# A change to a kernel

A Trainium2 kernel in Tile for eight cores. Each change is traced through the code before it is run; then its result is given, and at the end why.

## The inputs

From the reference program:

~~~python
D_MODEL = 1024
BATCH = 1
SEQ = 128
DEPTH = 2
DEC_BATCH = 1
DEC_SEQ = 256
PAST_LEN = 128
GRID_W = 64
N_ATTN_LAYERS = (DEPTH + 1) // 2
N_FOURIER_LAYERS = DEPTH // 2
HEAD_DIM = 64
ATTN_WIDTH = D_MODEL // 2
N_HEADS = ATTN_WIDTH // HEAD_DIM
N_KV_HEADS = N_HEADS // 4
KV_GROUPS = N_HEADS // N_KV_HEADS
KV_WIDTH = N_KV_HEADS * HEAD_DIM
WINDOW = 128
Q_BLOCK = 128
POOL_WINDOWS = (2, 4, 8, 16)
POOL_GROUPS = len(POOL_WINDOWS)
POOL_WIDTH = D_MODEL // 2
POOL_GROUP_DIM = POOL_WIDTH // POOL_GROUPS
MIX_IN_A = ATTN_WIDTH + 2 * KV_WIDTH + POOL_WIDTH
MIX_OUT_A = ATTN_WIDTH + POOL_WIDTH
FOURIER_GROUPS = 4
FOURIER_WIDTH = D_MODEL
FOURIER_GROUP_DIM = FOURIER_WIDTH // FOURIER_GROUPS
N_EXPERT_GROUPS = 4
EXPERTS_PER_GROUP = 4
N_EXPERTS = N_EXPERT_GROUPS * EXPERTS_PER_GROUP
TOP_K = 2
D_EXPERT = D_MODEL // 2
ROPE_THETA = 10000.0
EPS = 1e-6
NEG = -1e30
kernel_name = "hybrid_dit_window_pool_fourier_hmoe_step"
~~~

The reference program's inputs, by name, type and shape, before any split over the cores:

~~~text
x_prompt: bfloat16 [1, 128, 1024]
x_sample: bfloat16 [1, 256, 1024]
cache_k: bfloat16 [1, 1, 128, 2, 64]
cache_v: bfloat16 [1, 1, 128, 2, 64]
c: bfloat16 [1, 1024]
c_ctx: bfloat16 [1024]
ada_w: bfloat16 [2, 1024, 6144]
ada_b: bfloat16 [2, 6144]
norm_mix: bfloat16 [2, 1024]
norm_ffn: bfloat16 [2, 1024]
a_w_in: bfloat16 [1, 1024, 1280]
a_q_norm: bfloat16 [1, 64]
a_k_norm: bfloat16 [1, 64]
a_sink: bfloat16 [1, 8]
pool_w: bfloat16 [1, 4, 128, 128]
pool_scale: bfloat16 [1, 512]
a_w_out: bfloat16 [1, 1024, 1024]
f_w_in: bfloat16 [1, 1024, 1024]
f_w_out: bfloat16 [1, 1024, 1024]
router_g_w: bfloat16 [2, 1024, 4]
router_g_b: bfloat16 [2, 4]
router_e_w: bfloat16 [2, 1024, 16]
router_e_b: bfloat16 [2, 16]
moe_w1: bfloat16 [2, 16, 1024, 512]
moe_w3: bfloat16 [2, 16, 1024, 512]
moe_w2: bfloat16 [2, 16, 512, 1024]
~~~

## The kernel

This version passes the check below.

~~~python
import numpy as np
from contextlib import ExitStack
import ml_dtypes
import concourse.bass as bass
from concourse import mybir
from concourse.kernels.custom_comms import mesh
F32 = mybir.dt.float32
BF = mybir.dt.bfloat16
FH = mybir.dt.float16
ALU = mybir.AluOpType
ACT = mybir.ActivationFunctionType
AX = mybir.AxisListType
G8 = [list(range(8))]
CAP = 96
EIGHT = ("core_a", "core_b", "hbm")
def input_shard_spec():
    return {
        "c": (None, EIGHT),
        "c_ctx": (EIGHT,),
        "ada_w": (None, EIGHT, None),
        "cache_k": (None, None, None, "core_a", None),
        "cache_v": (None, None, None, "core_a", None),
        "a_sink": (None, EIGHT),
        "pool_w": (None, ("core_a", "core_b"), None, "hbm"),
        "pool_scale": (None, EIGHT),
        "f_w_in": (None, None, ("core_a", "core_b")),
        "moe_w1": (None, EIGHT, None, None),
        "moe_w3": (None, EIGHT, None, None),
        "moe_w2": (None, EIGHT, None, None),
    }
def _constants():
    f = {}
    bf, fh = ml_dtypes.bfloat16, np.float16
    eye = np.eye(128, dtype=np.float32)
    t = np.arange(256)
    band = np.where(np.abs(t[:, None] - t[None, :]) <= 128, 0.0, -1e30)
    band = band.reshape(2, 128, 256).transpose(1, 0, 2).reshape(128, 512)
    blk2 = np.zeros((128, 2), np.float32)
    blk2[:64, 0] = 1
    blk2[64:, 1] = 1
    f["kb"] = np.concatenate([eye, band, blk2], 1).astype(bf)
    fr = 10000.0 ** (-np.arange(16, dtype=np.float64) / 16)
    cos = np.zeros((128, 256))
    sin = np.zeros((128, 256))
    rot = np.zeros((128, 128))
    for p in range(128):
        d = p % 64
        pos = (t // 64) if d < 32 else (t % 64)
        i = d % 32
        a = pos * fr[i % 16]
        cos[p], sin[p] = np.cos(a), np.sin(a)
        if i < 16:
            rot[p + 16, p] = -1.0
        else:
            rot[p - 16, p] = 1.0
    f["rope"] = np.stack([cos, sin], 1).astype(np.float32)
    tri = (np.arange(128)[:, None] < np.arange(128)[None, :]).astype(np.float32)
    iota = np.tile(1000.0 + np.arange(128), (128, 1))
    f["kh"] = np.concatenate([eye, tri + 1000 * eye, iota, rot], 1).astype(fh)
    pool = []
    for w in (2, 4, 8, 16):
        def mat(T):
            n = np.arange(T)
            lo = np.clip(n - w // 2, 0, T)
            hi = np.clip(n + w // 2, 0, T)
            m = ((n[None, :] >= lo[:, None]) & (n[None, :] < hi[:, None])) / (hi - lo)[:, None]
            return (m - np.eye(T)).T
        ms = mat(256).reshape(2, 128, 256).transpose(1, 0, 2).reshape(128, 512)
        pool.append(np.concatenate([mat(128), ms], 1))
    f["pool"] = np.stack(pool).astype(fh)
    n = np.arange(256)
    an = 2 * np.pi * (np.outer(n, n) % 256) / 256
    cc, sc = np.cos(an) / 16, np.sin(an) / 16
    ch = []
    for h in range(2):
        m = np.concatenate([cc[:, h * 128 : h * 128 + 128], sc[:, h * 128 : h * 128 + 128]], 1)
        ch.append(m.reshape(2, 128, 256).transpose(1, 0, 2).reshape(128, 512))
    f["chan"] = np.stack(ch).astype(fh)
    a1 = 2 * np.pi * (np.outer(n[:128], n[:128]) % 128) / 128
    r1 = 1 / np.sqrt(128.0)
    pr = np.concatenate([np.cos(a1) * r1, -np.sin(a1) * r1], 1)
    sm = np.stack([cc, -sc], 0).reshape(2, 2, 128, 256).transpose(2, 0, 1, 3).reshape(128, 1024)
    f["dft"] = np.concatenate([pr, sm], 1).astype(fh)
    return f
def kernel(tc, ins, outs):
    nc = tc.nc
    C = {k: nc.inline_tensor(v, name="cst_" + k) for k, v in _constants().items()}
    pid = nc.sync.partition_id()
    with ExitStack() as st:
        sb = st.enter_context(tc.sbuf_pool(name="sb", bufs=1))
        wp = st.enter_context(tc.sbuf_pool(name="wp", bufs=2))
        ps = st.enter_context(tc.psum_pool(name="ps", bufs=7))
        psw = st.enter_context(tc.psum_pool(name="psw", bufs=1))
        st.enter_context(tc.manual_schedule(engines={mybir.EngineType.SP, mybir.EngineType.PE, mybir.EngineType.Pool}))
        _body(nc, tc, ins, outs, C, pid, sb, wp, ps, psw, st)
def _body(nc, tc, ins, outs, C, pid, sb, wp, ps, psw, st):
    V, S, P, T = nc.vector, nc.scalar, nc.gpsimd, nc.tensor
    dma = nc.sync.dma_start
    I32 = mybir.dt.int32
    early_cm = tc.sbuf_pool(name="early", bufs=1)
    scratch = [early_cm.__enter__()]
    def t_(name, shape, dt=F32, tag=None):
        return sb.tile(shape, dt, name=name, tag=tag or name)
    def e_(name, shape, dt=F32, tag=None):
        return scratch[0].tile(shape, dt, name=name, tag=tag or name)
    def w_(name, shape, dt=F32):
        return wp.tile(shape, dt, name=name)
    def bank(shape, dt=F32):
        return ps.tile(shape, dt, name="bk")
    def mm(out, lhsT, rhs, start=True, stop=True):
        T.matmul(out, lhsT, rhs, start=start, stop=stop)
    queue = []
    def after(i, j):
        tc.add_manual_dep(i.ins, j.ins.name, mybir.DependencyInfo(mybir.DependencyClass.Sync, mybir.DependencyReason.DATA), reason="pace")
    def bulk(out, in_):
        i = dma(out=out, in_=in_)
        if len(queue) >= 2:
            after(i, queue[-2])
        queue.append(i)
        return i
    xc = {"n": 0}
    def open_exchanges(outs_):
        if xc.get("cm"):
            xc["cm"].__exit__(None, None, None)
        xc["cm"] = tc.collective(replica_groups=G8, shared_outs=outs_, sems=len(outs_))
        xc["cc"] = xc["cm"].__enter__()
        xc["n"] = 0
    def bcast(out, in_, **kw):
        cc, sem = xc["cc"], xc["cc"].sems[xc["n"]]
        xc["n"] += 1
        cc.remote_dma_broadcast_einops(out, in_, remote_sem=sem, **kw)
        cc.wait_inc(sem, 16, acquire=[out])
    mhalf = t_("mhalf", [128, 8])
    P.memset(mhalf[:], -0.5)
    def rsq(out, in_, scale, shape, nm):
        m = t_("rq" + nm, shape)
        V.tensor_scalar(m[:], in_, scale, 1e-6, ALU.mult, ALU.add)
        n = 1
        for d in shape[1:]:
            n *= d
        P.tensor_tensor(out, m[:], mhalf[0 : shape[0], 0:n], ALU.pow)
    wm = t_("wm", [128, 512], FH)
    V.memset(wm[:], 0.0)
    wmb = psw.tile([128, 512], F32, name="wmb")
    def keep_warm(n):
        for _ in range(n):
            mm(wmb[:], wm[:, 0:128], wm[:])
    shr = t_("shr", [128, 1024], FH)
    strm = t_("strm", [128, 3, 128], FH)
    ones1 = t_("ones1", [128, 1], BF)
    onesh = t_("onesh", [128, 128], FH)
    one1 = t_("one1", [1, 48])
    rb = {"Gw": t_("Gw", [128, 3, 2, 128], FH), "acts": [t_("act%d" % e, [128, 4, 128], FH) for e in range(2)]}
    P.memset(shr[:], 0.0)
    P.memset(strm[:], 0.0)
    P.memset(strm[:, 0, 0:1], 1.0)
    P.memset(strm[:, 1:3, 1:2], 1.0)
    P.memset(ones1[:], 1.0)
    P.memset(onesh[:], 1.0)
    P.memset(one1[:], 1.0)
    P.memset(rb["Gw"][:], 0.0)
    for e in range(2):
        P.memset(rb["acts"][e][:], 0.0)
    mr = {(l, g): t_("mr%d%s" % (l, g), [128, 8, n]) for l, g, n in ((0, "a", 32), (0, "b", 64), (1, "c", 32), (1, "d", 64))}
    orecv = t_("orecv", [128, 8, 48], FH)
    frecv = t_("frecv", [128, 8, 48], FH)
    rall = t_("rall", [128, 3])
    kvall = t_("kvall", [128, 8, 128], BF)
    open_exchanges([mr[0, "a"][:], mr[0, "b"][:], orecv[:], kvall[:]])
    warm = t_("warm", [128, 2])
    V.memset(warm[:], 0.0)
    S.activation(warm[:], warm[:], ACT.Tanh)
    cT = t_("cT", [128, 2], BF)
    dma(out=cT[:, 0:1], in_=ins["c_ctx"][:].rearrange("(p a) -> p a", a=1))
    dma(out=cT[:, 1:2], in_=ins["c"][0].rearrange("(p a) -> p a", a=1))
    ada = {}
    ada[0, 0] = t_("ada00", [128, 3072], BF, "w1_10")
    ada[0, 1] = t_("ada01", [128, 3072], BF, "w3_10")
    dma(out=ada[0, 0][:, 0:2048], in_=ins["ada_w"][0, :, 0:2048])
    xt = e_("xt", [128, 3, 1024], BF)
    xs = ins["x_sample"][0].rearrange("(a p) d -> p a d", p=128)
    dma(out=xt[:, 1, :], in_=xs[:, 0])
    dma(out=xt[:, 2, :], in_=xs[:, 1])
    dma(out=xt[:, 0, :], in_=ins["x_prompt"][0])
    kh = t_("kh", [128, 512], FH)
    dma(out=kh[:], in_=C["kh"][:])
    idh, tri, iota, rot = (kh[:, 128 * i : 128 * i + 128] for i in range(4))
    rows = e_("rows", [128, 128], BF)
    dma(out=rows[0:96, :], in_=ins["ada_b"].rearrange("l (c p) -> (l c) p", p=128))
    dma(out=rows[96:112, :], in_=ins["norm_mix"].rearrange("l (c p) -> (l c) p", p=128))
    dma(out=rows[112:128, :], in_=ins["norm_ffn"].rearrange("l (c p) -> (l c) p", p=128))
    kb = t_("kb", [128, 642], BF)
    dma(out=kb[:], in_=C["kb"][:])
    idb, band, blk2 = kb[:, 0:128], kb[:, 128:640].rearrange("p (a b) -> p a b", a=2), kb[:, 640:642]
    win = ins["a_w_in"][0].rearrange("(k p) n -> p k n", p=128)
    wqk = e_("wqk", [128, 8, 128], BF)
    wvu = e_("wvu", [128, 8, 192], BF)
    wfirst = dma(out=wqk[:, :, 0:64], in_=win[:, :, bass.ds(pid * 64, 64)])
    dma(out=wqk[:, :, 64:128], in_=win[:, :, bass.ds((pid // 4) * 64 + 512, 64)])
    dma(out=wvu[:, :, 0:64], in_=win[:, :, bass.ds((pid // 4) * 64 + 640, 64)])
    dma(out=wvu[:, :, 64:192], in_=win[:, :, bass.ds((pid // 2) * 128 + 768, 128)])
    gq = t_("gq", [128, 1], BF)
    dma(out=gq[0:64, :], in_=ins["a_q_norm"][0].rearrange("(p a) -> p a", a=1))
    dma(out=gq[64:128, :], in_=ins["a_k_norm"][0].rearrange("(p a) -> p a", a=1))
    rope = e_("rope", [128, 2, 256])
    dma(out=rope[:], in_=C["rope"][:])
    for i in range(2):
        bulk(ada[0, 1][:, 1536 * i : 1536 * i + 1536], ins["ada_w"][0, :, 3072 + 1536 * i : 4608 + 1536 * i])
    dma(out=ada[0, 0][:, 2048:3072], in_=ins["ada_w"][0, :, 2048:3072])
    sink = t_("sink", [128, 1], BF)
    dma(out=sink[:], in_=ins["a_sink"][0:1, 0:1].to_broadcast([128, 1]))
    ckv = e_("ckv", [128, 2, 64], BF)
    dma(out=ckv[:, 0, :], in_=ins["cache_k"][0, 0, :, 0, :])
    dma(out=ckv[:, 1, :], in_=ins["cache_v"][0, 0, :, 0, :])
    poolm = e_("poolm", [128, 640], FH)
    dma(out=poolm[:], in_=C["pool"][bass.ds(pid // 2, 1)].rearrange("a p n -> (a p) n"))
    pw = e_("pw", [128, 64], BF)
    dma(out=pw[:], in_=ins["pool_w"][0, 0])
    osc = t_("osc", [128, 1], BF)
    V.memset(osc[0:64, :], 1.0)
    dma(out=osc[64:128, :], in_=ins["pool_scale"][0].rearrange("(p a) -> p a", a=1))
    xo = e_("xo", [48, 1024], BF)
    dma(out=xo[0:16, :], in_=ins["x_prompt"][0, bass.ds(pid * 16, 16), :])
    dma(out=xo[16:32, :], in_=ins["x_sample"][0, bass.ds(pid * 16, 16), :])
    dma(out=xo[32:48, :], in_=ins["x_sample"][0, bass.ds(pid * 16 + 128, 16), :])
    wr = [t_("wr%d" % l, [128, 8, 20], BF) for l in range(2)]
    br = [t_("br%d" % l, [1, 20], BF) for l in range(2)]
    def load_router(l):
        dma(out=wr[l][:, :, 0:4], in_=ins["router_g_w"][l].rearrange("(k p) n -> p k n", p=128))
        dma(out=wr[l][:, :, 4:20], in_=ins["router_e_w"][l].rearrange("(k p) n -> p k n", p=128))
        dma(out=br[l][:, 0:4], in_=ins["router_g_b"][l : l + 1])
        dma(out=br[l][:, 4:20], in_=ins["router_e_b"][l : l + 1])
    load_router(0)
    fwi = t_("fwi", [128, 8, 256], BF)
    bulk(fwi[:], ins["f_w_in"][0].rearrange("(k p) n -> p k n", p=128))
    chan = t_("chan", [128, 2, 256], FH)
    dma(out=chan[:], in_=C["chan"][bass.ds(pid % 2, 1)].rearrange("a p (c n) -> (a p) c n", c=2))
    fT = t_("fT", [128, 2, 1024], BF)
    wout = t_("wout", [128, 8, 1024], BF)
    for i in range(2):
        for h in range(2):
            bulk(wout[64 * i : 64 * i + 64, 4 * h : 4 * h + 4], ins["a_w_out"][0, 512 * i + 256 * h : 512 * i + 256 * h + 256].rearrange("(r p) n -> p r n", p=64))
    W1, W3, W2 = {}, {}, {}
    def load_w13(l, e):
        g = "%d%d" % {(1, 0): (0, 0), (1, 1): (1, 0)}.get((l, e), (l, e))
        W1[l, e] = t_("w1_%d%d" % (l, e), [128, 8, 512], BF, "w1_" + g)
        W3[l, e] = t_("w3_%d%d" % (l, e), [128, 8, 512], BF, "w3_" + g)
        for W, nm in ((W1, "moe_w1"), (W3, "moe_w3")):
            for h in range(2):
                bulk(W[l, e][:, 4 * h : 4 * h + 4, :], ins[nm][l, e, 512 * h : 512 * h + 512].rearrange("(k p) n -> p k n", p=128))
    def load_w2(l, e):
        g = "%d%d" % {(1, 0): (0, 0), (1, 1): (1, 0)}.get((l, e), (l, e))
        W2[l, e] = t_("w2_%d%d" % (l, e), [128, 4, 1024], BF, "w2_" + g)
        for h in range(2):
            bulk(W2[l, e][:, 2 * h : 2 * h + 2, :], ins["moe_w2"][l, e, 256 * h : 256 * h + 256].rearrange("(k p) n -> p k n", p=128))
    load_w13(0, 0)
    sl = t_("sl", [128, 2])
    th0 = t_("th0", [128, 2])
    sc = t_("sc", [128, 4], FH)
    S.activation(th0[:], cT[:], ACT.Tanh, scale=0.5)
    V.tensor_scalar(sl[:], cT[:], 0.5, None, ALU.mult)
    V.scalar_tensor_tensor(sl[:], th0[:], 1.0, sl[:], ALU.add, ALU.mult)
    V.tensor_copy(sc[:, 0:2], sl[:])
    V.tensor_tensor(sc[:, 2:4], sl[:], sc[:, 0:2], ALU.subtract)
    M = [t_("M%d" % l, [128, 48, 2]) for l in range(2)]
    rowT = t_("rowT", [128, 128])
    pend = {}
    def mods_mm(l, c0, n, tag):
        a = bank([128, n, 4])
        for i in range(n):
            q = (c0 + i) % 24
            w = ada[l, (c0 + i) // 24][:, q * 128 : q * 128 + 128]
            mm(a[:, i, :], w, sc[:])
        lo = t_("ml" + tag, [128, n, 2])
        snd = t_("ms" + tag, [128, n, 2])
        rcv = mr[l, tag]
        S.copy(lo[:], a[:, :, 2:4])
        return V.tensor_tensor(snd[:], a[:, :, 0:2], lo[:], ALU.add), rcv, snd
    def mods_send(l, c0, n, tag, done=None):
        i, rcv, snd = done or mods_mm(l, c0, n, tag)
        bcast(rcv[:], snd[:].rearrange("p n c -> p (n c)"), repeat="R p f -> S p R f")
        pend[tag] = (l, c0, n, rcv)
        return i
    def mods_recv(tag):
        l, c0, n, rcv = pend[tag]
        m = M[l][:, c0 : c0 + n, :]
        V.tensor_reduce(m.rearrange("p n c -> p (n c)"), rcv[:].rearrange("p r f -> p f r"), AX.X, ALU.add)
        V.tensor_tensor(m, m, rowT[:, 48 * l + c0 : 48 * l + c0 + n].unsqueeze(2).to_broadcast([128, n, 2]), ALU.add)
    def gs_of(l, v, row0, nm):
        g = t_(nm, [128, 8, 2])
        V.scalar_tensor_tensor(g[:], M[l][:, v * 8 : v * 8 + 8, :], 1.0, rowT[:, row0 : row0 + 8].unsqueeze(2).to_broadcast([128, 8, 2]), ALU.add, ALU.mult)
        return g
    def expand(src, nm, tag=None):
        e = t_(nm, [128, 8, 48], F32, tag)
        P.tensor_copy(e[:, :, 0:16], src[:, :, 0:1].to_broadcast([128, 8, 16]))
        P.tensor_copy(e[:, :, 16:48], src[:, :, 1:2].to_broadcast([128, 8, 32]))
        return e
    snd_a = mods_send(0, 0, 16, "a")
    after(wfirst, snd_a)
    keep_warm(7)
    rps = bank([128, 128], BF)
    T.transpose(rps[:], rows[:], idb)
    S.copy(rowT[:], rps[:])
    keep_warm(3)
    ssx = t_("ssx", [128, 3])
    junk = e_("junk", [128, 1024], BF, "h0")
    junk2 = e_("junk2", [128, 1024], BF)
    rsx = t_("rsx", [128, 3])
    xn = e_("xn", [128, 3, 1024], FH)
    xnT = e_("xnT", [128, 8, 384], FH)
    for i in (1, 2, 0):
        if i == 2:
            V.scalar_tensor_tensor(junk2[:], xt[:, i, :], 1.0, xt[:, i, :], ALU.mult, ALU.mult, accum_out=ssx[:, i : i + 1])
        else:
            S.activation(junk[:], xt[:, i, :], ACT.Square, accum_out=ssx[:, i : i + 1])
        rsq(rsx[:, i : i + 1], ssx[:, i : i + 1], 1.0 / 1024, [128, 1], "x%d" % i)
        V.tensor_scalar(xn[:, i, :], xt[:, i, :], rsx[:, i : i + 1], None, ALU.mult)
        b = bank([128, 8, 128], FH)
        for k in range(8):
            T.transpose(b[:, k, :], xn[:, i, k * 128 : k * 128 + 128], idh)
        S.copy(xnT[:, 0:4, i * 128 : i * 128 + 128], b[:, 0:4])
        V.tensor_copy(xnT[:, 4:8, i * 128 : i * 128 + 128], b[:, 4:8])
    idf = t_("idf", [128, 128])
    P.tensor_copy(idf[:], idh)
    gf = t_("gf", [128, 1])
    P.tensor_scalar(gf[0:64, :], gq[0:64, :], 0.125, None, ALU.mult)
    P.tensor_copy(gf[64:128, :], gq[64:128, :])
    mods_recv("a")
    gs0 = gs_of(0, 1, 96, "gs0")
    h0 = e_("h0", [128, 8, 384], FH)
    for k in range(8):
        for c, a, b in ((0, 0, 128), (1, 128, 384)):
            o, i_, g, m = h0[:, k, a:b], xnT[:, k, a:b], gs0[:, k, c : c + 1], M[0][:, k, c : c + 1]
            if c == 0 and k % 2:
                P.tensor_scalar(o, i_, g, m, ALU.mult, ALU.add)
            elif c == 1 and k % 2:
                S.activation(o, i_, ACT.Identity, scale=g, bias=m)
            else:
                V.tensor_scalar(o, i_, g, m, ALU.mult, ALU.add)
    z = bank([128, 384])
    for k in range(8):
        mm(z[:], wqk[:, k, :], h0[:, k, :], k == 0, k == 7)
    sq = e_("sq", [128, 384], BF)
    S.activation(sq[:], z[:], ACT.Square)
    zg = e_("zg", [128, 384])
    V.tensor_scalar(zg[:], z[:], gf[:], None, ALU.mult)
    vu = e_("vu", [128, 3, 192], FH)
    ss = bank([128, 3, 2])
    def vu_tile(i):
        b = bank([128, 192])
        for k in range(8):
            mm(b[:], h0[:, k, i * 128 : i * 128 + 128], wvu[:, k, :], k == 0, k == 7)
        S.copy(vu[:, i, :], b[:])
    vu_tile(0)
    for i in range(3):
        mm(ss[:, i, :], sq[:, i * 128 : i * 128 + 128], blk2)
    rz = e_("rz", [128, 3, 2])
    rsq(rz[:].rearrange("p a b -> p (a b)"), ss[:].rearrange("p a b -> p (a b)"), 1.0 / 64, [128, 6], "z")
    vu_tile(1)
    vu_tile(2)
    rzx = e_("rzx", [128, 3, 2, 64])
    V.tensor_copy(rzx[:], rz[:].unsqueeze(3).to_broadcast([128, 3, 2, 64]))
    rzb = bank([128, 384])
    for i in range(3):
        mm(rzb[:, i * 128 : i * 128 + 128], rzx[:, i].rearrange("p a b -> p (a b)"), idf[:])
    zn = e_("zn", [128, 384], FH)
    V.tensor_tensor(zn[:], zg[:], rzb[:], ALU.mult)
    ckT = e_("ckT", [64, 128], BF)
    b = bank([64, 128], BF)
    T.transpose(b[:], ckv[:, 0, :], idb)
    S.copy(ckT[:], b[:])
    pb = bank([128, 384])
    mm(pb[:, 0:128], vu[:, 0, 64:192], poolm[:, 0:128])
    mm(pb[:, 128:384], vu[:, 1, 64:192], poolm[:, 128:384], True, False)
    mm(pb[:, 128:384], vu[:, 2, 64:192], poolm[:, 384:640], False, True)
    pooled = e_("pooled", [128, 384], FH)
    S.copy(pooled[:], pb[:])
    rp = bank([128, 256])
    mm(rp[:], rot, zn[:, 128:384])
    qkp = e_("qkp", [64, 2, 384], FH)
    V.tensor_copy(qkp[:, 0, 0:128], zn[0:64, 0:128])
    V.tensor_copy(qkp[:, 1, 0:128], zn[64:128, 0:128])
    t1 = e_("t1", [128, 256])
    t2 = e_("t2", [128, 256])
    V.tensor_tensor(t1[:], zn[:, 128:384], rope[:, 0, :], ALU.mult)
    V.tensor_tensor(t2[:], rp[:], rope[:, 1, :], ALU.mult)
    V.tensor_tensor(qkp[:, 0, 128:384], t1[0:64], t2[0:64], ALU.add)
    V.tensor_tensor(qkp[:, 1, 128:384], t1[64:128], t2[64:128], ALU.add)
    snk = t_("snk", [128, 1])
    P.tensor_copy(snk[:], sink[:])
    oscf = t_("oscf", [128, 1])
    P.tensor_copy(oscf[:], osc[:])
    mods_send(0, 16, 32, "b")
    ob = bank([128, 384])
    sco, pes, dgs = [], [], []
    for i in range(3):
        q = qkp[:, 0, i * 128 : i * 128 + 128]
        n = 128 if i == 0 else 384
        s = bank([128, n])
        if i == 0:
            mm(s[:], q, qkp[:, 1, 0:128])
        else:
            mm(s[:, 0:256], q, qkp[:, 1, 128:384], True, False)
            mm(s[:, 0:256], idb, band[:, i - 1, :], False, True)
            mm(s[:, 256:384], q, ckT[:])
        sco.append(s)
    mm(ob[64:128, :], pw[:], pooled[:])
    pT = e_("pT", [128, 3, 384], FH)
    for i in range(3):
        n = 128 if i == 0 else 384
        s = sco[i]
        m = e_("m%d" % i, [128, 1])
        V.tensor_reduce(m[:], s[:], AX.X, ALU.max)
        nm = e_("nm%d" % i, [128, 1])
        V.tensor_scalar(nm[:], m[:], snk[:], -1.0, ALU.max, ALU.mult)
        pe = e_("pe%d" % i, [128, 384], FH)
        den = e_("den%d" % i, [128, 1])
        esk = e_("esk%d" % i, [128, 1])
        S.activation(esk[:], snk[:], ACT.Exp, bias=nm[:])
        S.activation(pe[:, 0:n], s[:], ACT.Exp, bias=nm[:], accum_out=den[:])
        V.tensor_tensor(den[:], den[:], esk[:], ALU.add)
        V.reciprocal(den[:], den[:])
        dg = e_("dg%d" % i, [128, 128], FH)
        V.tensor_scalar(dg[:], idh, den[:], None, ALU.mult)
        pes.append(pe)
        dgs.append(dg)
    pbk = []
    for i in range(3):
        n = 128 if i == 0 else 384
        b = bank([128, 384])
        for j in range(n // 128):
            mm(b[:, j * 128 : j * 128 + 128], pes[i][:, j * 128 : j * 128 + 128], dgs[i][:])
        (S.copy if i == 2 else V.tensor_copy)(pT[:, i, 0:n], b[:, 0:n])
    for i in range(3):
        o = ob[0:64, i * 128 : i * 128 + 128]
        if i == 0:
            mm(o, vu[:, 0, 0:64], pT[:, 0, 0:128])
        else:
            mm(o, vu[:, 1, 0:64], pT[:, i, 0:128], True, False)
            mm(o, vu[:, 2, 0:64], pT[:, i, 128:256], False, False)
            mm(o, ckv[:, 1, :], pT[:, i, 256:384], False, True)
    osend = e_("osend", [128, 8, 48], FH)
    V.tensor_scalar(osend[:].rearrange("p s (j t) -> p s j t", j=3), ob[:].rearrange("p (j s t) -> p s j t", j=3, s=8), oscf[:], None, ALU.mult)
    bcast(orecv[:], osend[:], rearrange="R p S f -> S p R f")
    mods_recv("b")
    kvs = t_("kvs", [128, 128], BF)
    b = bank([128, 64], FH)
    T.transpose(b[:], qkp[:, 1, 0:128], idh[0:64, 0:64])
    S.copy(kvs[:, 0:64], b[:])
    S.copy(kvs[:, 64:128], vu[:, 0, 0:64])
    bcast(kvall[:], kvs[:], repeat="R p f -> S p R f")
    xT = t_("xT", [128, 8, 48])
    b = bank([128, 8, 48], BF)
    for k in range(8):
        T.transpose(b[:, k, :], xo[:, k * 128 : k * 128 + 128], idb[0:48, 0:48])
    S.copy(xT[:], b[:])
    for g in range(4):
        b = bank([128, 2, 256], BF)
        for i in range(2):
            for c in range(2):
                T.transpose(b[:, c, i * 128 : i * 128 + 128], fwi[:, 2 * g + i, c * 128 : c * 128 + 128], idb)
        S.copy(fT[:, :, g * 256 : g * 256 + 256], b[:])
    gate = [None, None]
    GS, SH, G5 = [None, None], [None, None], [None, None]
    cL = [None, None]
    gate[0] = expand(M[0][:, 16:24, :], "gate0")
    wrf = [t_("wrf%d" % l, [128, 8, 20]) for l in range(2)]
    brf = [t_("brf%d" % l, [1, 20]) for l in range(2)]
    sh16 = [t_("sh16%d" % l, [128, 8, 2], FH) for l in range(2)]
    SHx = [None, None]
    def ffn_prep(l):
        SHx[l] = expand(M[l][:, 24:32, :], "SHx%d" % l, "SHx")
        P.tensor_copy(sh16[l][:], M[l][:, 24:32, :])
    def router_prep(l):
        P.tensor_copy(wrf[l][:], wr[l][:])
        P.tensor_copy(brf[l][:], br[l][:])
    def ffn_consts(l):
        b = bank([48, 20])
        mm(b[:], one1[:], brf[l][:], True, False)
        for k in range(8):
            mm(b[:], SHx[l][:, k, :], wrf[l][:, k, :], False, k == 7)
        cL[l] = t_("cL%d" % l, [48, 20])
        S.copy(cL[l][:], b[:])
    def shift_rows(l):
        b = bank([2, 1024], FH)
        for k in range(8):
            T.transpose(b[:, k * 128 : k * 128 + 128], sh16[l][:, k, :], idh)
        S.copy(shr[0:2, :], b[:])
    HV = (slice(0, 4), slice(4, 8))
    def proj(src, w):
        out = []
        for s in HV:
            o = bank([128, 4, 48])
            for j in range(4):
                for r in range(8):
                    jj = s.start + j
                    mm(o[:, j, :], w[:, r, jj * 128 : jj * 128 + 128], src[:, r, :], r == 0, r == 7)
            out.append((s, o[:]))
        return out
    def resid(x, s, pp, g, o):
        t = w_("rs", [128, 4, 48])
        V.tensor_tensor(t[:], pp, g[:, s, :], ALU.mult)
        V.tensor_tensor(o[:, s, :], t[:], x[:, s, :], ALU.add)
    def advance(x, p, g, gs, nm):
        o = t_("x" + nm, [128, 8, 48])
        a16 = t_("a16" + nm, [128, 8, 48], FH, "a16")
        q = w_("nsq", [128, 8, 48], BF)
        for s, pp in p:
            resid(x, s, pp, g, o)
            V.tensor_tensor(a16[:, s, :], o[:, s, :], gs[:, s, :], ALU.mult)
            S.activation(q[:, s, :], o[:, s, :], ACT.Square)
        return o, a16, q
    def stats_sum(q):
        b = bank([48, 1])
        for k in range(8):
            mm(b[:], q[:, k, :], ones1[:], k == 0, k == 7)
        return b
    def stats(b, nm):
        r = t_("r" + nm, [48, 1])
        rsq(r[:], b[:], 1.0 / 1024, [48, 1], nm)
        return r
    pr = proj(orecv, wout)
    ffn_prep(0)
    router_prep(0)
    GS[0] = expand(gs_of(0, 4, 112, "gsf0"), "GS0")
    ffn_consts(0)
    x1 = advance(xT, pr, gate[0], GS[0], "1")
    gates = [None, None]
    def moe(l, front, wait, mid, late):
        x, a16, q = front
        a = t_("a%d" % l, [128, 8, 48], F32, "a")
        hn, cr, ch, yr = rb["hn"], rb["cr"], rb["ch"], rb["yr"]
        hs = e_("hs", [48, 1024], FH)
        tb = []
        for s in HV:
            b = bank([48, 512], FH)
            for k in range(4):
                T.transpose(b[:, k * 128 : k * 128 + 128], a16[:, s.start + k, :], idh)
            tb.append(b)
            V.tensor_tensor(a[:, s, :], x[:, s, :], GS[l][:, s, :], ALU.mult)
        sb_ = stats_sum(q)
        lg = bank([48, 20])
        for k in range(8):
            mm(lg[:], a[:, k, :], wrf[l][:, k, :], k == 0, k == 7)
        S.copy(hs[:, 0:512], tb[0][:])
        V.tensor_copy(hs[:, 512:1024], tb[1][:])
        bcast(hn[:], hs[:], repeat="R (j p) f -> S (R p) j f", sizes={"p": 16})
        r = stats(sb_, "f%d" % l)
        shift_rows(l)
        L = w_("rL", [48, 20])
        V.scalar_tensor_tensor(L[:], lg[:], r[:], cL[l][:], ALU.mult, ALU.add)
        gm = w_("rgm", [48, 1])
        V.tensor_reduce(gm[:], L[:, 0:4], AX.X, ALU.max)
        pen = w_("rpen", [48, 4])
        V.tensor_scalar(pen[:], L[:, 0:4], gm[:], -1.0, ALU.is_ge, ALU.add)
        lm = w_("rlm", [48, 4, 4])
        V.scalar_tensor_tensor(lm[:], pen[:].unsqueeze(2).to_broadcast([48, 4, 4]), 1e30, L[:, 4:20].rearrange("p (a b) -> p a b", a=4), ALU.mult, ALU.add)
        t8 = w_("rt8", [48, 8])
        lf = lm[:].rearrange("p a b -> p (a b)")
        V.max(t8[:], lf)
        msk = w_("msk", [48, 8, 2])
        P.tensor_copy(msk[:, :, 0:1], r[:].unsqueeze(1).to_broadcast([48, 8, 1]))
        gates[l] = V.tensor_scalar(msk[:].bitcast(FH)[:, :, 2:4], lf.rearrange("p (s e) -> p s e", e=2), t8[:, 1:2], None, ALU.is_ge)
        bcast(cr[:], msk[:].rearrange("p s e -> p (s e)"), rearrange="R (j p) (S e) -> S (R p) j e", sizes={"p": 16, "e": 2})
        nm1 = w_("rnm", [48, 1])
        V.tensor_scalar(nm1[:], t8[:, 0:1], -1.0, None, ALU.mult)
        ngm = w_("rngm", [48, 1])
        V.tensor_scalar(ngm[:], gm[:], -1.0, None, ALU.mult)
        e = w_("re", [48, 16])
        S.activation(e[:], lf, ACT.Exp, bias=nm1[:])
        eg = w_("reg", [48, 4])
        gsum = w_("rgs", [48, 1])
        S.activation(eg[:], L[:, 0:4], ACT.Exp, bias=ngm[:], accum_out=gsum[:])
        es = w_("res", [48, 16])
        ssum = w_("rss", [48, 1])
        V.scalar_tensor_tensor(es[:], lf, t8[:, 1:2], e[:], ALU.is_ge, ALU.mult, accum_out=ssum[:])
        V.tensor_tensor(ssum[:], ssum[:], gsum[:], ALU.mult)
        V.reciprocal(ssum[:], ssum[:])
        comb = w_("rcomb", [48, 16])
        V.tensor_scalar(comb[:], es[:], ssum[:], 0.5, ALU.mult, ALU.mult)
        bcast(ch[:], comb[:], rearrange="R (j p) (S e) -> S (R p) j e", sizes={"p": 16, "e": 2})
        if wait:
            wait()
            keep_warm(3)
        else:
            keep_warm(6)
        mask = [cr[:, j].bitcast(FH)[:, 2:4] for j in range(3)]
        rk = bank([128, 8])
        for j in range(3):
            mm(rk[:, 2 * j : 2 * j + 2], tri, mask[j], j == 0, False)
            for jj in range(j):
                mm(rk[:, 2 * j : 2 * j + 2], onesh[:], mask[jj], False, False)
        for j in range(3):
            mm(rk[:, 6:8], onesh[:], mask[j], False, j == 2)
        pos = rk
        posx = w_("posx", [128, 6])
        cnt = w_("cnt", [128, 1], I32)
        pk = posx
        def keep_positions():
            V.tensor_copy(pk[:], rk[:, 0:6])
            V.tensor_reduce(cnt[:], rk[:, 6:8], AX.X, ALU.max)
        G = e_("G", [128, 3, 2, CAP], FH)
        Gw, acts = rb["Gw"], rb["acts"]
        GT = e_("GT", [128, 2, 384], FH)
        Sm = e_("Sm", [128, 2 * CAP], FH)
        hsel = e_("hsel", [128, 8, 2 * CAP], FH)
        y = e_("y", [128, 2, 1024], FH)
        ysb = e_("ys", [128, 2, 8, 4, 48], FH)
        ys = [ysb[:, i] for i in range(2)]
        def experts(rnd, pos):
            sm = bank([128, 2 * CAP])
            sel = [bank([128, 2, 2 * CAP]) for _ in range(4)]
            for j in range(3):
                for e in range(2):
                    c = 2 * j + e
                    V.tensor_scalar(G[:, j, e, :], iota[:, 0:CAP], pos[:, c : c + 1], cr[:, j, 0:1], ALU.is_equal, ALU.mult)
                g = G[:, j].rearrange("p a b -> p (a b)")
                mm(sm[:], strm[:, j, :], g, j == 0, j == 2)
                for k in range(8):
                    mm(sel[k // 2][:, k % 2, :], hn[:, j, k * 128 : k * 128 + 128], g, j == 0 and k % 2 == 0, False)
            if rnd == 0:
                keep_positions()
            V.tensor_scalar(Sm[:], sm[:], 0.0, None, ALU.is_gt)
            for kk in range(4):
                b = sel[kk]
                for k2 in range(2):
                    k = 2 * kk + k2
                    mm(b[:, k2, :], shr[:, k * 128 : k * 128 + 128], Sm[:], False, k2 == 1)
                (V.tensor_copy if kk % 2 else S.copy)(hsel[:, 2 * kk : 2 * kk + 2, :], b[:])
            if rnd == 0:
                G5[l] = expand(M[l][:, 40:48, :], "G5%d" % l)
            for j in range(3):
                for e in range(2):
                    c = 2 * j + e
                    P.tensor_scalar(Gw[:, j, e, 0:CAP], iota[:, 0:CAP], pk[:, c : c + 1], ch[:, j, e : e + 1], ALU.is_equal, ALU.mult)
            for e in range(2):
                p1 = [bank([128, 2, CAP]) for _ in range(2)]
                p3 = [bank([128, 2, CAP]) for _ in range(2)]
                for f in range(4):
                    for W, p in ((W1, p1), (W3, p3)):
                        for k in range(8):
                            mm(p[f // 2][:, f % 2, :], W[l, e][:, k, f * 128 : f * 128 + 128], hsel[:, k, e * CAP : e * CAP + CAP], k == 0, k == 7)
                if rnd == 0 and l == 0 and e == 1:
                    mods_send(1, 0, 16, "c")
                for h in range(2):
                    th = w_("th", [128, 2, CAP])
                    S.activation(th[:], p1[h][:], ACT.Tanh, scale=0.5)
                    u = w_("u", [128, 2, CAP])
                    V.scalar_tensor_tensor(u[:], th[:], 1.0, p1[h][:], ALU.add, ALU.mult)
                    V.tensor_tensor(acts[e][:, 2 * h : 2 * h + 2, 0:CAP], u[:], p3[h][:], ALU.mult)
            for e in range(2):
                b = bank([128, 3, 128], FH)
                for j in range(3):
                    T.transpose(b[:, j, :], Gw[:, j, e, :], idh)
                S.copy(GT[:, e, :].rearrange("s (r j p) -> s r j p", r=8, j=3), b[:].rearrange("s j (r p) -> s r j p", r=8))
            if rnd == 0 and mid:
                mid()
            for e in range(2):
                for h in range(2):
                    b = bank([128, 512])
                    for f in range(4):
                        mm(b[:], acts[e][:, f, :], W2[l, e][:, f, 512 * h : 512 * h + 512], f == 0, f == 3)
                    (V.tensor_copy if h else S.copy)(y[:, e, 512 * h : 512 * h + 512], b[:])
            for k in range(8):
                b = bank([128, 384])
                for e in range(2):
                    mm(b[:], y[:, e, k * 128 : k * 128 + 128], GT[:, e, :], e == 0, e == 1)
                o = ys[k // 4][:, :, k % 4, :]
                bb = b[:].rearrange("p (r t) -> p r t", r=8)
                if rnd:
                    V.tensor_tensor(o, bb, o, ALU.add)
                else:
                    (V.tensor_copy if k % 2 else S.copy)(o, bb)
        experts(0, rk)
        n_max = nc.values_load(cnt[0:1, 0:1], min_val=0, max_val=384)
        with tc.If(n_max > CAP):
            for rnd in range(1, 384 // CAP):
                V.tensor_scalar(posx[:], posx[:], -float(CAP), None, ALU.add)
                experts(rnd, posx)
        for i in range(2):
            bcast(yr[i][:].rearrange("p r k t -> p r (k t)"), ys[i].rearrange("p r k t -> p r (k t)"), rearrange="R p S f -> S p R f")
        if late:
            late()
        out = []
        for i in range(2):
            o = bank([128, 4, 48])
            for q in range(8):
                mm(o[:], idh, yr[i][:, q], q == 0, q == 7)
            out.append((slice(4 * i, 4 * i + 4), o[:]))
        return out
    early_cm.__exit__(None, None, None)
    scratch[0] = st.enter_context(tc.sbuf_pool(name="late", bufs=1, reuse_waits="tile"))
    def moe_buffers():
        rb["hn"] = e_("hn", [128, 3, 1024], FH)
        rb["cr"] = t_("cr", [128, 3, 2])
        rb["yr"] = [e_("yr%d" % i, [128, 8, 4, 48], FH) for i in range(2)]
        rb["ch"] = t_("ch", [128, 3, 2])
        return [rb["hn"][:], rb["cr"][:], rb["ch"][:], rb["yr"][0][:], rb["yr"][1][:]]
    hm = e_("hm", [128, 8, 8, 48], FH)
    open_exchanges(moe_buffers() + [mr[1, "c"][:], mr[1, "d"][:], hm[:], rall[:], frecv[:]])
    dft = e_("dft", [128, 1280], FH)
    held = len(queue) + 1
    load_w13(0, 1)
    ada[1, 0] = t_("ada10", [128, 3072], BF, "w1_10")
    ada[1, 1] = t_("ada11", [128, 3072], BF, "w3_10")
    load_w2(0, 0)
    bulk(ada[1, 0][:, 0:2048], ins["ada_w"][1, :, 0:2048])
    load_w2(0, 1)
    load_router(1)
    dma(out=dft[:], in_=C["dft"][:])
    bulk(ada[1, 0][:, 2048:3072], ins["ada_w"][1, :, 2048:3072])
    for h in range(2):
        bulk(ada[1, 1][:, 1536 * h : 1536 * h + 1536], ins["ada_w"][1, :, 3072 + 1536 * h : 4608 + 1536 * h])
    fwo = t_("fwo", [128, 8, 1024], BF, "wout")
    for h in range(4):
        bulk(fwo[:, 2 * h : 2 * h + 2], ins["f_w_out"][0, 256 * h : 256 * h + 256].rearrange("(r p) n -> p r n", p=128))
    L1 = {}
    shb = []
    def wait0():
        for i in range(2):
            after(queue[held + i], gates[0])
        AB = L1["AB"] = e_("AB", [128, 8, 256], FH)
        for g in range(4):
            b = bank([128, 2, 256])
            for i in range(2):
                k = 2 * g + i
                for c in range(2):
                    mm(b[:, i, :], fT[:, c, k * 128 : k * 128 + 128], chan[:, c, :], c == 0, c == 1)
            if g % 2:
                after(V.tensor_copy(AB[:, 2 * g : 2 * g + 2, :], b[:]), gates[0])
            else:
                S.copy(AB[:, 2 * g : 2 * g + 2, :], b[:])
    def mid0():
        rc = mr[1, "c"]
        mt = e_("mt", [128, 4, 32])
        mc = M[1][:, 0:16, :]
        mf = mc.rearrange("p n c -> p (n c)")
        P.tensor_tensor(mt[:], rc[:, 0:4], rc[:, 4:8], ALU.add)
        P.tensor_tensor(mt[:, 0:2], mt[:, 0:2], mt[:, 2:4], ALU.add)
        P.tensor_tensor(mf, mt[:, 0], mt[:, 1], ALU.add)
        P.tensor_tensor(mc, mc, rowT[:, 48:64].unsqueeze(2).to_broadcast([128, 16, 2]), ALU.add)
        gs = L1["gs"] = t_("gsm", [128, 8, 2])
        P.tensor_scalar(gs[:], M[1][:, 8:16, :], 1.0, None, ALU.add)
        P.tensor_tensor(gs[:], gs[:], rowT[:, 104:112].unsqueeze(2).to_broadcast([128, 8, 2]), ALU.mult)
        for c in range(2):
            shb.append(e_("shb%d" % c, [128, 8, 128], FH))
            P.tensor_copy(shb[c][:], M[1][:, 0:8, c : c + 1].to_broadcast([128, 8, 128]))
        L1["GS"] = expand(L1["gs"], "GSm")
    def const_pq():
        cPQ = L1["cPQ"] = e_("cPQ", [128, 2, 256], FH)
        for c in range(2):
            b = bank([128, 256])
            for k in range(8):
                mm(b[:], shb[c][:, k, :], L1["AB"][:, k, :], k == 0, k == 7)
            S.copy(cPQ[:, c, :], b[:])
    def late0():
        keep_warm(3)
    y = moe(0, x1, wait0, mid0, late0)
    load_w13(1, 0)
    load_w2(1, 0)
    for h in range(2):
        dma(out=outs[2][0, 0, :, h, :], in_=kvall[:, 4 * h, 0:64])
        dma(out=outs[3][0, 0, :, h, :], in_=kvall[:, 4 * h, 64:128])
    AB = L1["AB"]
    x2, a16, q = advance(x1[0], y, G5[0], L1["GS"], "2")
    md = mods_mm(1, 16, 32, "d")
    bcast(hm[:].rearrange("p r k t -> p r (k t)"), a16[:].rearrange("p k t -> p (k t)"), repeat="R p f -> S p R f")
    r = stats(stats_sum(q), "m")
    bcast(rall[:].unsqueeze(2), r[:], repeat="R (j p) f -> S (R p) j f", sizes={"p": 16})
    const_pq()
    mods_send(1, 16, 32, "d", md)
    load_w13(1, 1)
    load_w2(1, 1)
    cPQ = L1["cPQ"]
    router_prep(1)
    fb = bank([128, 384])
    def dft_mm(src, first):
        for n, (c, kt) in enumerate(((0, 0), (1, 0), (0, 1), (1, 1))):
            o = 256 + c * 512 + kt * 256
            mm(fb[:, 128:384], src[1 + kt][:, c * 128 : c * 128 + 128], dft[:, o : o + 256], first and n == 0, False)
        mm(fb[:, 0:128], src[0][:, 0:128], dft[:, 0:128], False, False)
        mm(fb[:, 0:128], src[0][:, 128:256], dft[:, 128:256], False, not first)
    dft_mm([cPQ[:, 0, :], cPQ[:, 1, :], cPQ[:, 1, :]], True)
    hc = e_("hc", [128, 8, 384], FH, "ys")
    pq = [bank([128, 256]) for _ in range(3)]
    for k in range(8):
        (S.copy if k % 3 == 2 else V.tensor_copy)(hc[:, k].rearrange("p (j r t) -> p j r t", j=3, r=8), hm[:, :, k].rearrange("p r (j t) -> p j r t", j=3))
        for i in range(3):
            mm(pq[i][:], hc[:, k, i * 128 : i * 128 + 128], AB[:, k, :], k == 0, k == 7)
    PQ = e_("PQ", [128, 3, 256], FH)
    V.tensor_scalar(PQ[:, 1, :], pq[1][:], rall[:, 1:2], None, ALU.mult)
    S.activation(PQ[:, 2, :], pq[2][:], ACT.Identity, scale=rall[:, 2:3])
    V.tensor_scalar(PQ[:, 0, :], pq[0][:], rall[:, 0:1], None, ALU.mult)
    dft_mm([PQ[:, i, :] for i in range(3)], False)
    fsend = e_("fsend", [128, 8, 48], FH)
    for s, cp in zip(HV, (V.tensor_copy, S.copy)):
        cp(fsend[:, s, :].rearrange("p s (j t) -> p s j t", j=3), fb[:].rearrange("p (j s t) -> p s j t", j=3, s=8)[:, s])
    bcast(frecv[:], fsend[:], rearrange="R p S f -> S p R f")
    mods_recv("d")
    gate[1] = expand(M[1][:, 16:24, :], "gate1", "gate0")
    GS[1] = expand(gs_of(1, 4, 120, "gsf1"), "GS1", "GS0")
    ffn_prep(1)
    fall = e_("fall", [128, 2, 3, 512], BF, "hm")
    open_exchanges(moe_buffers() + [fall[:, 0], fall[:, 1]])
    keep_warm(6)
    pr = proj(frecv, fwo)
    ffn_consts(1)
    x3 = advance(x2, pr, gate[1], GS[1], "3")
    y = moe(1, x3, None, None, None)
    x4 = t_("x4", [128, 8, 48], BF)
    for h in range(2):
        resid(x3[0], y[h][0], y[h][1], G5[1], x4)
        b = bank([48, 512], BF)
        for k in range(4):
            T.transpose(b[:, k * 128 : k * 128 + 128], x4[:, 4 * h + k, :], idb)
        fin = e_("fin%d" % h, [48, 512], BF)
        S.copy(fin[:, 0:256], b[:, 0:256])
        V.tensor_copy(fin[:, 256:512], b[:, 256:512])
        bcast(fall[:, h], fin[:], repeat="R (j p) f -> S (R p) j f", sizes={"p": 16})
        dma(out=outs[0][0][:, 512 * h : 512 * h + 512], in_=fall[:, h, 0])
        dma(out=outs[1][0][:, 512 * h : 512 * h + 512].rearrange("(j q) d -> q j d", q=128), in_=fall[:, h, 1:3])
    xc["cm"].__exit__(None, None, None)
~~~

## The check

Each version is built for the chip and then run in the instruction-level simulator with its race detector on. The run must end, and the outputs must be finite and agree with the reference within bounds. A version can fail by a data race, a semaphore race, a deadlock, NaN or inf, wrong values, a read of memory that it has not written, or a refusal by the build. The simulator fills memory that was never written with NaN and refuses most reads of bytes that still belong to an earlier tile. Tile gives a tile its slot at its first write; tiles of one tag take their slots in the order in which the code first writes them, while other ready work may be reordered; a deadlock over slots is found when the kernel is built.

## Change 1, to the kernel above

~~~diff
--- before.py
+++ after.py
@@ -486,6 +486,7 @@
         for k in range(8):
             T.transpose(b[:, k * 128 : k * 128 + 128], sh16[l][:, k, :], idh)
         S.copy(shr[0:2, :], b[:])
+    gates = {}
     HV = (slice(0, 4), slice(4, 8))
     def proj(src, w):
         out = []
@@ -507,8 +508,8 @@
         q = w_("nsq", [128, 8, 48], BF)
         for s, pp in p:
             resid(x, s, pp, g, o)
-            V.tensor_tensor(a16[:, s, :], o[:, s, :], gs[:, s, :], ALU.mult)
-            S.activation(q[:, s, :], o[:, s, :], ACT.Square)
+            gates["a16"] = V.tensor_tensor(a16[:, s, :], o[:, s, :], gs[:, s, :], ALU.mult)
+            gates["q"] = S.activation(q[:, s, :], o[:, s, :], ACT.Square)
         return o, a16, q
     def stats_sum(q):
         b = bank([48, 1])
@@ -525,24 +526,22 @@
     GS[0] = expand(gs_of(0, 4, 112, "gsf0"), "GS0")
     ffn_consts(0)
     x1 = advance(xT, pr, gate[0], GS[0], "1")
-    gates = [None, None]
     def moe(l, front, wait, mid, late):
         x, a16, q = front
         a = t_("a%d" % l, [128, 8, 48], F32, "a")
         hn, cr, ch, yr = rb["hn"], rb["cr"], rb["ch"], rb["yr"]
         hs = e_("hs", [48, 1024], FH)
-        tb = []
-        for s in HV:
-            b = bank([48, 512], FH)
+        tb = [bank([48, 512], FH) for _ in HV]
+        for n, s in enumerate(HV):
+            if n:
+                sb_ = stats_sum(q)
             for k in range(4):
-                T.transpose(b[:, k * 128 : k * 128 + 128], a16[:, s.start + k, :], idh)
-            tb.append(b)
+                T.transpose(tb[n][:, k * 128 : k * 128 + 128], a16[:, s.start + k, :], idh)
             V.tensor_tensor(a[:, s, :], x[:, s, :], GS[l][:, s, :], ALU.mult)
-        sb_ = stats_sum(q)
         lg = bank([48, 20])
         for k in range(8):
             mm(lg[:], a[:, k, :], wrf[l][:, k, :], k == 0, k == 7)
-        S.copy(hs[:, 0:512], tb[0][:])
+        after(S.copy(hs[:, 0:512], tb[0][:]), gates["q"])
         V.tensor_copy(hs[:, 512:1024], tb[1][:])
         bcast(hn[:], hs[:], repeat="R (j p) f -> S (R p) j f", sizes={"p": 16})
         r = stats(sb_, "f%d" % l)
@@ -670,7 +669,7 @@
                 if rnd:
                     V.tensor_tensor(o, bb, o, ALU.add)
                 else:
-                    (V.tensor_copy if k % 2 else S.copy)(o, bb)
+                    gates["ys"] = (V.tensor_copy if k % 2 else S.copy)(o, bb)
         experts(0, rk)
         n_max = nc.values_load(cnt[0:1, 0:1], min_val=0, max_val=384)
         with tc.If(n_max > CAP):
@@ -712,8 +711,9 @@
     for h in range(2):
         bulk(ada[1, 1][:, 1536 * h : 1536 * h + 1536], ins["ada_w"][1, :, 3072 + 1536 * h : 4608 + 1536 * h])
     fwo = t_("fwo", [128, 8, 1024], BF, "wout")
-    for h in range(4):
+    def load_fwo(h):
         bulk(fwo[:, 2 * h : 2 * h + 2], ins["f_w_out"][0, 256 * h : 256 * h + 256].rearrange("(r p) n -> p r n", p=128))
+    load_fwo(0)
     L1 = {}
     shb = []
     def wait0():
@@ -754,8 +754,12 @@
                 mm(b[:], shb[c][:, k, :], L1["AB"][:, k, :], k == 0, k == 7)
             S.copy(cPQ[:, c, :], b[:])
     def late0():
-        keep_warm(3)
+        keep_warm(1)
     y = moe(0, x1, wait0, mid0, late0)
+    load_fwo(1)
+    load_fwo(2)
+    held_fwo = len(queue)
+    load_fwo(3)
     load_w13(1, 0)
     load_w2(1, 0)
     for h in range(2):
@@ -763,6 +767,7 @@
         dma(out=outs[3][0, 0, :, h, :], in_=kvall[:, 4 * h, 64:128])
     AB = L1["AB"]
     x2, a16, q = advance(x1[0], y, G5[0], L1["GS"], "2")
+    after(queue[held_fwo], gates["a16"])
     md = mods_mm(1, 16, 32, "d")
     bcast(hm[:].rearrange("p r k t -> p r (k t)"), a16[:].rearrange("p k t -> p (k t)"), repeat="R p f -> S p R f")
     r = stats(stats_sum(q), "m")
@@ -770,6 +775,7 @@
     const_pq()
     mods_send(1, 16, 32, "d", md)
     load_w13(1, 1)
+    held_last = len(queue) - 2
     load_w2(1, 1)
     cPQ = L1["cPQ"]
     router_prep(1)
@@ -807,6 +813,7 @@
     ffn_consts(1)
     x3 = advance(x2, pr, gate[1], GS[1], "3")
     y = moe(1, x3, None, None, None)
+    after(queue[held_last], gates[1])
     x4 = t_("x4", [128, 8, 48], BF)
     for h in range(2):
         resid(x3[0], y[h][0], y[h][1], G5[1], x4)
~~~

### Trace

1. The diff, hunk by hunk.
   - `gates = {}` now sits before `proj`; the list `[None, None]` is gone.
   - `advance` stores `gates["a16"]` (Vector) and `gates["q"]` (Scalar).
   - In `moe`, `tb` becomes two tiles made first, and `stats_sum(q)` moves between the two transpose groups. The copy of `tb[0]` gets an edge from `gates["q"]`. PSUM tag `bk`, 7 slots, is touched.
   - `gates["ys"]` is stored.
   - `fwo` (tag `wout`): slice 0 stays before `moe(0)`, slices 1 to 3 move after it, with `held_fwo`.
   - `late0` warms 1 time instead of 3.
   - Slice 3 gets an edge from `gates["a16"]`.
   - `held_last = len(queue) - 2` follows `load_w13(1, 1)`, and that entry gets an edge from `gates[1]`.

2. Names. `gates` is a dict in `_body` and is created before any caller. The first `advance(..., "1")` writes `"a16"` and `"q"` twice each, leaving the second half's instructions. `moe(0)` reads `gates["q"]` after that. `gates[l] = V.tensor_scalar(...)` uses keys 0 and 1. `wait0` reads `gates[0]` and is called from `moe(0)` after `gates[l]` is set. The last hunk reads `gates[1]` after `moe(1)`. `gates["ys"]` is never read. All keys exist when read. `after` needs `.ins` on what `S.copy` and `S.activation` return. The passing code already uses it on Vector, Pool-free and DMA results such as `after(V.tensor_copy(...), gates[0])`; engine builders of one family are being used alike here.

3. The transpose loop. With `HV` of two slices: trip n=0 writes `tb[0]` from `a16[:, 0..3]` and then `a[:, 0:4]`. Trip n=1 first calls `stats_sum(q)`, giving `sb_`, then writes `tb[1]` from `a16[:, 4..7]` and `a[:, 4:8]`. So `sb_` is assigned before `r = stats(sb_, ...)`. The loop variable `n` clashes with nothing: `n_max` is separate and `posx`, `rk` do not use it.

4. Could the new bank order starve? First writes on the tensor queue are now `tb[0]`, `sb_`, `tb[1]`, `lg`. The two tiles of `pr` may still be live: 2 + 4 = 6 of 7 slots, and with the bank of `ffn_consts` 7 of 7, even if none of these is freed. The bank of `ffn_consts` is freed by `S.copy(cL[l][:], b[:])`, which waits on nothing in `moe`, and the `pr` banks are freed by `resid`, which waits on nothing in that `moe` either. `stats_sum` needs all of `q`, which needs both `resid` calls, which need `pr`, already written. The tensor queue therefore waits on work that never waits on it in return.

5. Do two engines meet in one bank? Scalar reads `tb[0]` while the tensor engine may write `tb[1]`. They are separate `bank(...)` tiles of 48 × 512 fp16, 1 KiB per partition, each padded to its own bank. The single-column sum of `sb_` also has its own bank, so its start flag clears no other group's bits. This follows the bank × quadrant rule of the Trainium skill's page "PSUM — Partial Sum Buffer".

6. The edge `after(S.copy(hs[:, 0:512], tb[0][:]), gates["q"])`. Both run on Scalar. The second Square depends on `resid` of half 1 and not on `hs`. No reverse path exists, so the edge only orders the copy later. The data edge from the transposes to the copy remains.

7. `fwo` slices. Queue index: `load_fwo(1)`, `load_fwo(2)`, then `held_fwo = len(queue)`, then slice 3 is appended at exactly that index. Slices h = 0, 1, 2, 3 fill `fwo[:, 0:2]`, `[2:4]`, `[4:6]`, `[6:8]`, so all 8 rows are written. The first reader is `proj(frecv, fwo)`, much later in the text, so each load precedes the read and Tile makes the wait. The tile takes the `wout` slot at slice 0, as before, after `proj(orecv, wout)`.

8. Could slice 3 block its own gate? Slice 3 on the sync queue waits for the second `a16` write of `advance(..., "2")`. That needs `y` (from `yr`, sent inside `moe(0)`), `G5[0]` and `L1["GS"]`. Behind slice 3 on the sync queue are `load_w13(1, 0)`, `load_w2(1, 0)`, the `outs[2]`/`outs[3]` stores and later loads. None feeds `a16` of layer 1's front. `ada[1, *]` and the router loads were issued earlier. The paced edge of the next bulk on `queue[-2]` only points backwards. No loop closes.

9. The last gate's index. `load_w13(1, 1)` appends four: W1 h=0, W1 h=1, W3 h=0, W3 h=1. `len - 2` is W3 h=0. It waits for the mask of `moe(1)`, and with it, in sync-queue order, W3 h=1 and both halves of W2(1,1). The first use of these is in `experts` for e=1, after the mask matmuls on the tensor queue. The chain to `gates[1]` is `lg`, `r`, `cL[1]`, `t8`: these use `wr[1]`, `br[1]`, `fwo`, `frecv`, `dft`, all loaded by sync DMAs ahead of W3. None uses W3 or W2(1,1).

10. Does anything else needed before `gates[1]` sit behind W3 on the sync queue? In the text after it come the `frecv` send, `open_exchanges(moe_buffers() + ...)` and the `hn` send. `rsq` for `r` is on Pool after the `hn` send, so a send that needs peers' readiness stands before `gates[1]`. If the sends or ready signals went out on the sync queue, every core would stall here. Which engine carries them is decided inside `remote_dma_broadcast_einops` and `tc.collective`, which are not printed. The printed structure points away from sync: `mods_send(0, 0, 16, "a")` would otherwise stand behind all paced weight loads up to `load_w13(0, 0)`, although `wfirst` is made to wait for the very result it sends, an ordering meant to favour the exchange. The page gives no ground to assert a cycle, so it remains a residual risk only.

11. The edge is recorded after `moe(1)`'s `tc.If`, but both endpoints lie between the first and second `If`: W3's load after `moe(0)`, the mask before `values_load`. No edge enters or leaves a conditional. `values_load` itself comes later than the mask.

12. `keep_warm(1)` writes `wmb`, which nothing reads; two fewer trips remove matmuls and no waits on data.

13. Weighing. No new bytes, no new tiles and no new operand kinds appear; each moved read keeps its writer, and the dependencies visible in print are acyclic. The riskiest new access is the gated W3(1,1) load, closed by the fact that its first reader, `mm(p[f // 2]...)` for e=1, follows the mask. The unseen engine of the ready signals leaves some chance of a deadlock. The forecast is that the version passes.

Verdict before the run: it passes the check (chance of passing: 76 in 100).

### Result

The version passed the check.

## Why change 1 passed

A near version deadlocked:

~~~text
concourse.bass_interp.DeadlockException: Deadlock detected!
Core 0, ins I-744, InstDMACopy from kernel.py::116 deadlocked waiting for instruction I-2098, InstTensorTensor from kernel.py::511 to complete in instruction I-744
Core 0, ins I-1201, InstTensorLoad from kernel.py::674 deadlocked waiting for instruction I-744, InstDMACopy from kernel.py::116 to start in instruction I-1201
Core 0, ins I-1204, InstRegisterAlu from kernel.py::674 deadlocked waiting for instruction I-1201, InstTensorLoad from kernel.py::674 to start in instruction I-1204
[cut]
~~~

From that version to this one:

~~~diff
--- before.py
+++ after.py
@@ -712,7 +712,7 @@
         bulk(ada[1, 1][:, 1536 * h : 1536 * h + 1536], ins["ada_w"][1, :, 3072 + 1536 * h : 4608 + 1536 * h])
     fwo = t_("fwo", [128, 8, 1024], BF, "wout")
-    held_fwo = len(queue)
-    for h in range(4):
+    def load_fwo(h):
         bulk(fwo[:, 2 * h : 2 * h + 2], ins["f_w_out"][0, 256 * h : 256 * h + 256].rearrange("(r p) n -> p r n", p=128))
+    load_fwo(0)
     L1 = {}
     shb = []
@@ -757,5 +757,8 @@
         keep_warm(1)
     y = moe(0, x1, wait0, mid0, late0)
-    after(queue[held_fwo + 1], gates["ys"])
+    load_fwo(1)
+    load_fwo(2)
+    held_fwo = len(queue)
+    load_fwo(3)
     load_w13(1, 0)
     load_w2(1, 0)
@@ -765,5 +768,5 @@
     AB = L1["AB"]
     x2, a16, q = advance(x1[0], y, G5[0], L1["GS"], "2")
-    after(queue[held_fwo + 3], gates["a16"])
+    after(queue[held_fwo], gates["a16"])
     md = mods_mm(1, 16, 32, "d")
     bcast(hm[:].rearrange("p r k t -> p r (k t)"), a16[:].rearrange("p k t -> p (k t)"), repeat="R p f -> S p R f")
~~~

The tightest place is the last `fwo` slice, gated by `after(queue[held_fwo], gates["a16"])`. `manual_schedule` names SP, and the message shows a later instruction unable to start until the DMA starts. The Trainium skill's DMA page says a semaphore wait happens on the issuing sequencer, before dispatch. So a gated load stalls everything behind it there, and its gate must not depend on any of that.

In the near version all four `bulk` calls stood before `moe(0, ...)`. The printed lines of the message give the cycle except its last link. DMA I-744 waits for I-2098, the `tensor_tensor` that writes `a16` in `advance`. I-1201, the load from `n_max = nc.values_load(...)`, waits for I-744 to start, and I-1204 waits for I-1201. The code gives the last link: the `a16` gate comes from `advance(x1[0], y, ..., "2")`, and `y` is summed from `yr`, which is sent from `ys` only after `tc.If(n_max > CAP)` may have rewritten it. The gate therefore stands behind a branch on that value, which closes the cycle.

In this version `load_fwo(3)` stands after `y = moe(0, ...)`, so the `values_load` is ahead of it. `held_fwo = len(queue)` is taken just before, so the edge lands on slice 3. The repair also drops the near version's `gates["ys"]` edge on slice 1; the printed lines do not name that edge, and its copy stands before the `values_load`. The other newly gated load is safe in the same respect: W3(1,1) is issued after `moe(0)`, and `gates[1]` is written before the `values_load` of `moe(1)`.

The trace in hindsight. Step 8 rightly found nothing behind slice 3 that feeds its gate, while step 13 ranked the W3(1,1) load as the riskiest access. Step 8 did not name the `values_load` of `moe(0)`, the instruction that the near version trapped, so the risk that the near version ran into was closed without its deciding line; step 11 used `values_load` only for the W3 gate.

Step 9 is false in "`fwo`, `frecv`, `dft`, all loaded by sync DMAs": `frecv` is filled by `bcast(frecv[:], fsend[:], ...)`, and that call stands after `load_w13(1, 1)`, not ahead of W3.

Step 10 rested on left-out lines, the engine that issues the broadcasts and ready signals. The pass settles that no such cycle arises in the simulator; a chip run was not run.

To carry over. When a load on a manually ordered queue is gated on a later result, list every instruction behind it on that queue, register loads such as `values_load` before a `tc.If` included, and check that the gate needs none of them.
